# A change to a kernel

A Trainium2 kernel in Tile for eight cores. Each change is traced through the code before it is run; then its result is given, and at the end why.

## The inputs

From the reference program:

~~~python
D_MODEL = 1024
BATCH = 1
SEQ = 4096
DEPTH = 1
MIX_WIDTH = D_MODEL
CONV_WIDTH = MIX_WIDTH // 2
ATTN_HEADS = 8
HEAD_DIM = (MIX_WIDTH - CONV_WIDTH) // ATTN_HEADS
ATTN_WIDTH = ATTN_HEADS * HEAD_DIM
CONV_K = 3
DILATED_CONFIGS = ((128, 1), (512, 4), (2048, 16))
Q_BLOCK = 128
NUM_BUCKETS = 32
MAX_DISTANCE = 1024
EPS = 1e-6
NEG = -1e30
kernel_name = "hybrid_shortconv_dilated_attn_block"
_drawn_inputs = setup_float32
def setup_float32(seed: int = 0) -> dict:
    key = jax.random.key(0)
    ks = jax.random.split(key, 9)
    proj_cols = 4 * CONV_WIDTH + 4 * ATTN_WIDTH
    x = jax.random.normal(ks[0], (BATCH, SEQ, D_MODEL), jnp.float32)
    norm_w = 1.0 + 0.05 * jax.random.normal(ks[1], (D_MODEL,), jnp.float32)
    w_in = jax.random.normal(ks[2], (D_MODEL, proj_cols), jnp.float32) * D_MODEL ** -0.5
    conv_w = jax.random.normal(ks[3], (CONV_K, CONV_WIDTH), jnp.float32) * CONV_K ** -0.5
    conv_b = 0.01 * jax.random.normal(ks[4], (CONV_WIDTH,), jnp.float32)
    q_norm_w = 1.0 + 0.05 * jax.random.normal(ks[5], (HEAD_DIM,), jnp.float32)
    k_norm_w = 1.0 + 0.05 * jax.random.normal(ks[6], (HEAD_DIM,), jnp.float32)
    rel_bias = 0.5 * jax.random.normal(ks[7], (NUM_BUCKETS, ATTN_HEADS), jnp.float32)
    w_out = jax.random.normal(ks[8], (MIX_WIDTH, D_MODEL), jnp.float32) * MIX_WIDTH ** -0.5
    return {"x": x, "norm_w": norm_w, "w_in": w_in, "conv_w": conv_w, "conv_b": conv_b,
            "q_norm_w": q_norm_w, "k_norm_w": k_norm_w, "rel_bias": rel_bias, "w_out": w_out}
def setup_float32(seed=0):
    import zlib
    import numpy as np
    out = dict(_drawn_inputs(seed))
    spreads = {}
    factors = {'conv_b': 8.0, 'q_norm_w': 8.0, 'k_norm_w': 8.0, 'rel_bias': 3.227}
    for name, (base, spread) in spreads.items():
        noise = np.random.default_rng([zlib.crc32(name.encode()), seed]).standard_normal(out[name].shape)
        drawn = base * np.exp(spread * noise) if base else spread * noise
        out[name] = __import__('jax').numpy.asarray(drawn.astype(out[name].dtype))
    for name, factor in factors.items():
        out[name] = (out[name] * factor).astype(out[name].dtype)
    return out
def setup_inputs():
    return {k: jnp.asarray(v).astype(jnp.bfloat16) for k, v in setup_float32(0).items()}
~~~

## The kernel

This version passes the check below.

~~~python
import contextlib
import math
import numpy as np
import concourse.bass as bass
from concourse import mybir
F32 = mybir.dt.float32
F16 = mybir.dt.float16
BF16 = mybir.dt.bfloat16
ACT = mybir.ActivationFunctionType
ALU = mybir.AluOpType
ALL = [list(range(8))]
NEG = -1e30
EPS = 1e-6
DIL = (1, 4, 16)
def input_shard_spec():
    return {}
def _bucket(rel):
    n = np.abs(rel)
    nf = np.maximum(n, 1).astype(np.float32)
    large = 8 + (np.log(nf / np.float32(8)) / np.float32(math.log(128.0)) * np.float32(8)).astype(np.int32)
    large = np.minimum(large, 15)
    return np.where(rel > 0, 16, 0) + np.where(n < 8, n, large)
def _consts():
    onehot = np.zeros((33, 3, 512), np.float32)
    for g, d in enumerate(DIL):
        for i in range(512):
            rel = i - 255
            if abs(rel) <= 64:
                onehot[int(_bucket(np.array(rel * d))), g, i] = 1.0
            else:
                onehot[32, g, i] = NEG
    p = np.arange(128)
    sel = np.zeros((128, 40, 128), np.float32)
    s = 0
    for d in (4, 16):
        w = 128 // d
        for r in range(d):
            sel[:, s, :] = (p[None, :] % d == r) & (p[None, :] // d == p[:, None] % w)
            s += 1
    for d in (4, 16):
        w = 128 // d
        for t in range(d):
            sel[:, s, :] = (p[None, :] // w == t) & (p[None, :] % w == p[:, None] // d)
            s += 1
    msk = np.zeros((128, 40), np.float32)
    msk[:, 0:4] = p[:, None] // 32 == np.arange(4)[None]
    msk[:, 4:20] = p[:, None] // 8 == np.arange(16)[None]
    msk[:, 20:24] = p[:, None] % 4 == np.arange(4)[None]
    msk[:, 24:40] = p[:, None] % 16 == np.arange(16)[None]
    blk = np.kron(np.eye(2), np.ones((64, 64))) / 64.0
    return onehot, sel, msk, blk
def kernel(tc, ins, outs):
    nc = tc.nc
    import ml_dtypes
    from concourse.libnrt import PhysicalAddress, get_dma_mask_from_physical, logical_to_physical_core_id
    bf = ml_dtypes.bfloat16
    xf = ins["x"].rearrange("b s d -> (b s) d")
    outf = outs[0].rearrange("b s d -> (b s) d")
    onehot_np, sel_np, msk_np, blk_np = _consts()
    hm_np = np.ones((8, 8, 1), np.float32)
    hm_np[0, 0] = 0.0
    hm_np[7, 7] = 0.0
    blob_np = np.concatenate([np.eye(128), blk_np, msk_np], axis=1)
    c_blob = nc.inline_tensor(blob_np.astype(bf), name="c_blob")
    c_onehot = nc.inline_tensor(onehot_np.astype(bf).reshape(33, 1536), name="c_onehot")
    c_sel = nc.inline_tensor(sel_np.astype(bf).reshape(128, 40 * 128), name="c_sel")
    c_hm = nc.inline_tensor(hm_np, name="c_hm")
    bline = nc.dram_tensor("bline", [3, 128 * 512 + 512], BF16)
    vdram = nc.dram_tensor("vdram", [4096, 64], F16)
    KB = 1024
    ET = mybir.EngineType
    pid = nc.partition_id()
    first = pid == 0
    nc.scalar.preload_act_table_set("natural_log_exp_and_others")
    with (
        tc.sbuf_pool(name="const", bufs=1) as cp,
        tc.sbuf_pool(name="ovl", bufs=1) as op,
        tc.sbuf_pool(name="work", bufs=2) as wp,
        tc.psum_pool(name="ps", bufs=4) as pp,
        contextlib.ExitStack() as stack,
    ):
        stack.enter_context(tc.manual_schedule(engines={ET.PE, ET.Activation, ET.DVE, ET.Pool, ET.SP}))
        xs = cp.tile([128, 4, 1024], BF16, name="xs")
        def load_x(j):
            nc.sync.dma_start(out=xs[:, j, :], in_=xf[bass.ds(pid * 128 + 1024 * j, 128), :])
        load_x(0)
        load_x(1)
        zero = cp.tile([128, 512], BF16, name="zero")
        nc.vector.memset(zero[:], 0.0)
        epsb = cp.tile([128, 1], F32, name="epsb")
        nc.vector.memset(epsb[:], EPS)
        nw8 = cp.tile([8, 128], BF16, name="nw8")
        nc.scalar.dma_start(out=nw8[:], in_=ins["norm_w"].rearrange("(k p) -> k p", p=128))
        blob = cp.tile([128, 296], BF16, name="blob")
        nc.scalar.dma_start(out=blob[:], in_=c_blob[:, :])
        blk, msk = blob[:, 128:256], blob[:, 256:296]
        rb = cp.tile([33, 1], BF16, name="rb")
        nc.vector.memset(rb[:], 1.0)
        nc.gpsimd.dma_start(out=rb[0:32, :], in_=ins["rel_bias"][:, bass.ds(pid, 1)], allow_slow_non_contiguous=True)
        small = cp.tile([128, 2], BF16, name="small")
        nc.gpsimd.dma_start(out=small[0:64, 0:1], in_=ins["q_norm_w"].rearrange("(c o) -> c o", o=1))
        nc.gpsimd.dma_start(out=small[64:128, 0:1], in_=ins["k_norm_w"].rearrange("(c o) -> c o", o=1))
        onehot = op.tile([33, 3, 512], BF16, name="onehot", offset=104 * KB)
        nc.gpsimd.dma_start(out=onehot[:], in_=c_onehot.rearrange("k (g w) -> k g w", g=3))
        ident = cp.tile([128, 128], F16, name="ident")
        nc.vector.tensor_copy(out=ident[:], in_=blob[:, 0:128])
        wsrc = ins["w_in"].rearrange("(k p) c -> p k c", p=128)
        wsec = {}
        def load_sec(name, sec, off):
            wsec[name] = op.tile([128, 8, 512], BF16, name="w" + name, offset=off)
            nc.sync.dma_start(out=wsec[name][:], in_=wsrc[:, :, 512 * sec : 512 * sec + 512])
        wqk = op.tile([128, 8, 2, 512], BF16, name="wqk", offset=0)
        def load_qk(hh, k0, k1):
            for s in range(2):
                c0 = 2048 + 512 * s + 256 * hh
                nc.sync.dma_start(out=wqk[:, k0:k1, s, 256 * hh : 256 * hh + 256], in_=wsrc[:, k0:k1, c0 : c0 + 256])
        load_qk(0, 0, 4)
        load_x(2)
        load_qk(0, 4, 8)
        load_x(3)
        load_qk(1, 0, 8)
        xh = cp.tile([8, 1024], BF16, name="xh")
        nc.sync.dma_start(out=xh[0:1, :], in_=xf[bass.ds((pid * 128 + 4095) & 4095, 1), :])
        nc.sync.dma_start(out=xh[1:4, :], in_=xf[1023 : 1023 + 3072, :].rearrange("(j r) d -> j r d", j=3)[:, bass.ds(pid * 128, 1), :])
        nc.sync.dma_start(out=xh[4:7, :], in_=xf[128 : 128 + 3072, :].rearrange("(j r) d -> j r d", j=3)[:, bass.ds(pid * 128, 1), :])
        nc.sync.dma_start(out=xh[7:8, :], in_=xf[bass.ds((pid * 128 + 3200) & 4095, 1), :])
        hm = cp.tile([8, 1], F32, name="hm")
        nc.sync.dma_start(out=hm[:], in_=c_hm[bass.ds(pid, 1), :, :].rearrange("o r c -> (o r) c"))
        cwr = cp.tile([16, 128], BF16, name="cwr")
        nc.sync.dma_start(out=cwr[0:12, :], in_=ins["conv_w"].rearrange("t (b c) -> (t b) c", c=128))
        nc.sync.dma_start(out=cwr[12:16, :], in_=ins["conv_b"].rearrange("(b c) -> b c", c=128))
        load_sec("v", 6, 16 * KB)
        load_sec("u", 0, 48 * KB)
        load_sec("gc", 2, 56 * KB)
        load_sec("za", 7, 24 * KB)
        load_sec("zc", 3, 32 * KB)
        load_sec("gb", 1, 40 * KB)
        sel = cp.tile([128, 40, 128], BF16, name="sel")
        woc = cp.tile([128, 4, 1024], BF16, name="woc")
        warm = pp.tile([128, 512], F32, name="O", bufs=2)
        def dummies(n):
            for i in range(n):
                nc.tensor.matmul(warm[:], zero[:, 0:128], zero[:], start=True, stop=True, skip_group_check=True)
        dummies(14)
        nwT = cp.tile([128, 8], F32, name="nwT")
        pw = pp.tile([128, 8], BF16, name="mm", bufs=2)
        nc.tensor.transpose(pw[:], nw8[:], blob[0:8, 0:8])
        hT = op.tile([128, 8, 4, 128], F16, name="hT", offset=96 * KB)
        hTh = cp.tile([128, 8, 8], F16, name="hTh")
        vs = op.tile([128, 8, 4, 64], F16, name="vs", offset=72 * KB)
        def norm_scale(src, n):
            ss = wp.tile([128, 1], F32, name="ss", bufs=4)
            junk = wp.tile([128, 1024], BF16, name="junk", tag="X2", bufs=1)
            nc.scalar.activation(out=junk[0:n, :], in_=src, func=ACT.Square, accum_out=ss[0:n, :])
            lg = wp.tile([128, 1], F32, name="lg", bufs=4)
            nc.scalar.activation(out=lg[0:n, :], in_=ss[0:n, :], func=ACT.Ln, scale=1.0 / 1024, bias=epsb[0:n, :])
            rs = wp.tile([128, 1], F32, name="rs", bufs=4)
            nc.scalar.activation(out=rs[0:n, :], in_=lg[0:n, :], func=ACT.Exp, scale=-0.5)
            return rs
        def norm_mul(src, rs, n, act=False):
            hn = wp.tile([128, 1024], F16, name="hn", tag="hn", bufs=2)
            if act:
                nc.scalar.mul(hn[0:n, :], src, rs[0:n, :])
            else:
                nc.vector.tensor_scalar(out=hn[0:n, :], in0=src, scalar1=rs[0:n, :], scalar2=None, op0=ALU.mult)
            return hn
        def v_proj(j):
            ps = pp.tile([128, 512], F32, name="s")
            for k in range(8):
                nc.tensor.matmul(ps[:], hT[:, k, j, :], wsec["v"][:, k, :], start=(k == 0), stop=(k == 7))
            return ps
        def v_out(j, ps):
            nc.scalar.copy(out=vs[:, :, j, :], in_=ps[:].rearrange("p (h e) -> p h e", h=8))
        qkp = {}
        def qk_part(h, j0, nj, k0=0, k1=8):
            if h not in qkp:
                qkp[h] = pp.tile([128, 512], F32, name="mm", bufs=2) if h % 2 else pp.tile([128, 512], F32, name="s")
            for k in range(k0, k1):
                for s in range(2):
                    nc.tensor.matmul(qkp[h][64 * s : 64 * s + 64, 128 * j0 : 128 * j0 + 128 * nj], wqk[:, k, s, 64 * h : 64 * h + 64],
                                     hT[:, k, j0 : j0 + nj, :], start=(k == 0), stop=(k == 7))
        def transposed(j):
            pt = pp.tile([128, 8, 128], F16, name="s")
            for k in range(8):
                nc.tensor.transpose(pt[:, k, :], hns[j][:, 128 * k : 128 * k + 128], ident[:])
            return pt
        rss, hns = {}, {}
        def hT_out(j, pt):
            nc.vector.tensor_tensor(out=hT[:, :, j, :], in0=pt[:], in1=nwT[:].unsqueeze(2).to_broadcast((128, 8, 128)), op=ALU.mult)
        def stats(j, act=False):
            rss[j] = norm_scale(xs[:, j, :], 128)
            hns[j] = norm_mul(xs[:, j, :], rss[j], 128, act=act)
        stats(0)
        nc.vector.tensor_copy(out=nwT[:], in_=pw[:])
        hT_out(0, transposed(0))
        stats(1, act=True)
        dummies(3)
        for h in range(2):
            qk_part(h, 0, 1, 0, 4)
        hT_out(1, transposed(1))
        for h in range(2, 4):
            qk_part(h, 0, 1, 0, 4)
        stats(2)
        for h in range(4):
            qk_part(h, 0, 1, 4, 8)
        pt = transposed(2)
        stats(3)
        hT_out(2, pt)
        for h in range(2):
            qk_part(h, 1, 1)
        pt = transposed(3)
        for h in range(2, 4):
            qk_part(h, 1, 1)
        hT_out(3, pt)
        for h in range(4):
            qk_part(h, 2, 1)
        nrm = cp.tile([128, 1], F32, name="nrm")
        nc.vector.tensor_copy(out=nrm[:], in_=small[:, 0:1])
        nc.vector.tensor_scalar(out=nrm[0:64, :], in0=nrm[0:64, :], scalar1=0.125, scalar2=None, op0=ALU.mult)
        qks = op.tile([128, 4, 8, 128], F16, name="qks", offset=64 * KB)
        lhsb = cp.tile([33, 128], BF16, name="lhsb")
        bl = op.tile([128, 3, 512], BF16, name="bl", offset=107 * KB)
        tab = cp.tile([128, 3, 384], BF16, name="tab")
        cw = cp.tile([128, 16], F32, name="cw")
        def qk_proj(h):
            if h < 4:
                qk_part(h, 3, 1)
            else:
                qk_part(h, 0, 4)
            ps = qkp[h]
            sq = wp.tile([128, 512], BF16, name="sq", bufs=3)
            nc.scalar.activation(out=sq[:], in_=ps[:], func=ACT.Square)
            return ps, sq
        def qk_norm(h, ps, sq):
            pn = pp.tile([128, 512], F32, name="O", bufs=2)
            nc.tensor.matmul(pn[:], blk, sq[:], start=True, stop=True)
            lg = wp.tile([128, 512], F32, name="f5", tag="f5", bufs=5)
            nc.scalar.activation(out=lg[:], in_=pn[:], func=ACT.Ln, bias=epsb[:])
            rs = wp.tile([128, 512], F32, name="f5", tag="f5", bufs=5)
            nc.scalar.activation(out=rs[:], in_=lg[:], func=ACT.Exp, scale=-0.5)
            nc.vector.scalar_tensor_tensor(out=qks[:, :, h, :], in0=ps[:].rearrange("p (j t) -> p j t", j=4), scalar=nrm[:],
                                           in1=rs[:].rearrange("p (j t) -> p j t", j=4),
                                           op0=ALU.mult, op1=ALU.mult)
        def bias_line(g):
            if g == 0:
                nc.vector.tensor_copy(out=lhsb[:], in_=rb[:].to_broadcast((33, 128)))
            pb = pp.tile([128, 512], F32, name="s")
            nc.tensor.matmul(pb[:], lhsb[:], onehot[:, g, :], start=True, stop=True)
            nc.vector.tensor_copy(out=bl[:, g, :], in_=pb[:])
        pend = []
        for h in range(8):
            pend.append((h, *qk_proj(h)))
            if h in (2, 4, 6, 7):
                for _ in range(2 if h < 7 else 1):
                    qk_norm(*pend.pop(0))
            if h < 3:
                bias_line(h)
            elif h == 3:
                nc.sync.dma_start(out=bline[:, 0 : 128 * 512].rearrange("g (q w) -> q g w", w=512), in_=bl[:])
                rsh = norm_scale(xh[:], 8)
                nc.vector.tensor_tensor(out=rsh[0:8, :], in0=rsh[0:8, :], in1=hm[:], op=ALU.mult)
                hnh = norm_mul(xh[:], rsh, 8)
            elif h == 5:
                pt = pp.tile([128, 8, 8], F16, name="s")
                for k in range(8):
                    nc.tensor.transpose(pt[:, k, :], hnh[0:8, 128 * k : 128 * k + 128], ident[0:8, 0:8])
                nc.vector.tensor_tensor(out=hTh[:], in0=pt[:], in1=nwT[:].unsqueeze(2).to_broadcast((128, 8, 8)), op=ALU.mult)
            elif h == 6:
                nc.sync.dma_start(out=tab[:], in_=bline[:, 127 : 127 + 128 * 511].rearrange("g (q w) -> q g w", w=511)[:, :, 0:384])
                pw = pp.tile([128, 16], F32, name="s")
                nc.tensor.matmul(pw[:], cwr[:], ident[0:16, 0:16], start=True, stop=True)
                nc.vector.tensor_scalar(out=cw[:], in0=pw[:], scalar1=0.5, scalar2=None, op0=ALU.mult)
        NT = {0: 32, 1: 8, 2: 2}
        def tiles_of(half):
            return {
                0: [(0, 0, 16 * half + t) for t in range(16)],
                1: [(1, r, 4 * half + t) for r in range(4) for t in range(4)],
                2: [(2, r, half) for r in range(16)],
            }
        def start_of(g, pi):
            return min(max(2 * pi - 1, 0), 2 * NT[g] - 4)
        asil = cp.tile([128, 8, 2, 128], BF16, name="asil")
        pc = cp.tile([128, 4, 4, 130], BF16, name="pc")
        yc = cp.tile([128, 4, 512], BF16, name="yc")
        v4s = "p (j t) -> p j t"
        us = {}
        tcv = cp.tile([128, 4, 512], BF16, name="tcv")
        def posts(name, cb, ps):
            if name in ("za", "zc"):
                th = wp.tile([128, 512], F32, name="f5", tag="f5", bufs=5)
                out = asil[:, 2 * cb : 2 * cb + 2, :, :].rearrange("p h f t -> p (h f t)") if name == "za" else yc[:, cb, :]
                return [(1, lambda: nc.scalar.activation(out=th[:], in_=ps[:], func=ACT.Tanh, scale=0.5)),
                        (11, lambda: nc.vector.scalar_tensor_tensor(out=out, in0=th[:], scalar=1.0, in1=ps[:], op0=ALU.add, op1=ALU.mult))]
            if name == "gb":
                return [(2, lambda: nc.vector.tensor_tensor(out=yc[:, cb, :], in0=ps[:], in1=yc[:, cb, :], op=ALU.mult))]
            if name == "u":
                us[cb] = wp.tile([128, 512], F32, name="f5", tag="f5", bufs=5)
                if cb % 2:
                    return [(2, lambda: nc.scalar.copy(out=us[cb][:], in_=ps[:]))]
                return [(2, lambda: nc.vector.tensor_copy(out=us[cb][:], in_=ps[:]))]
            if name == "gc":
                return [(2, lambda: nc.vector.tensor_tensor(out=pc[:, cb, :, 1:129], in0=ps[:].rearrange(v4s, j=4),
                                                            in1=us[cb][:].rearrange(v4s, j=4), op=ALU.mult))]
        def conv(cb):
            t = wp.tile([128, 4, 128], F32, name="cv", tag="hn", bufs=2)
            nc.gpsimd.tensor_scalar(out=t[:], in0=pc[:, cb, :, 1:129], scalar1=cw[:, 4 + cb : 5 + cb], scalar2=cw[:, 12 + cb : 13 + cb],
                                    op0=ALU.mult, op1=ALU.add)
            for off, tap in ((0, 0), (2, 8)):
                t2 = wp.tile([128, 4, 128], F32, name="cv2", tag="hn", bufs=2)
                nc.gpsimd.tensor_scalar(out=t2[:], in0=pc[:, cb, :, off : off + 128], scalar1=cw[:, tap + cb : tap + cb + 1], scalar2=1.0,
                                        op0=ALU.mult, op1=ALU.mult)
                out = t[:] if off == 0 else tcv[:, cb, :].rearrange(v4s, j=4)
                nc.gpsimd.tensor_tensor(out=out, in0=t[:], in1=t2[:], op=ALU.add)
        def conv_gate(cb):
            nc.vector.tensor_tensor(out=yc[:, cb, :], in0=yc[:, cb, :], in1=tcv[:, cb, :], op=ALU.mult)
        cnt = [0]
        def projections(items):
            late = []
            def tick():
                for e in late:
                    e[0] -= 1
                for e in [e for e in late if e[0] <= 0]:
                    late.remove(e)
                    e[1]()
            for name, cb in items:
                if name == "halo":
                    ph = pp.tile([128, 2, 4, 2, 4], F32, name="O", bufs=2)
                    for s, nm_ in enumerate(("u", "gc")):
                        for c in range(4):
                            for k in range(8):
                                nc.tensor.matmul(ph[:, s, c, :, :], wsec[nm_][:, k, 128 * c : 128 * c + 128], hTh[:, k, :],
                                                 start=(k == 0), stop=(k == 7))
                            tick()
                            yield
                    uh = wp.tile([128, 4, 2, 4], F32, name="uh", bufs=1)
                    late.append([3, lambda: nc.vector.tensor_copy(out=uh[:], in_=ph[:, 0])])
                    late.append([4, lambda: nc.vector.tensor_tensor(out=pc[:, :, :, 0:130:129].rearrange("p b j s -> p b s j"), in0=ph[:, 1],
                                                                    in1=uh[:], op=ALU.mult)])
                    continue
                cnt[0] += 1
                ps = pp.tile([128, 512], F32, name=("mm", "mm", "O")[cnt[0] % 3], bufs=2)
                if name == "za":
                    for hh in range(2):
                        for k in range(8):
                            for jj in range(2):
                                c0 = 64 * (2 * cb + hh)
                                nc.tensor.matmul(ps[64 * jj : 64 * jj + 64, 256 * hh : 256 * hh + 256], wsec["za"][:, k, c0 : c0 + 64],
                                                 hT[:, k, jj::2, :], start=(k == 0), stop=(k == 7))
                            if k % 2:
                                tick()
                                if (hh, k) != (1, 7):
                                    yield
                    late += [list(e) for e in posts(name, cb, ps)]
                    yield
                    continue
                for k in range(8):
                    nc.tensor.matmul(ps[:], wsec[name][:, k, 128 * cb : 128 * cb + 128], hT[:, k, :, :], start=(k == 0), stop=(k == 7))
                    tick()
                    if k < 7:
                        yield
                late += [list(e) for e in posts(name, cb, ps)]
                yield
            while late:
                tick()
                yield
        side = projections([(nm_, c) for nm_ in ("u",) for c in range(4)] + [("halo", 0)]
                           + [(nm_, c) for nm_ in ("gc", "za", "zc", "gb") for c in range(4)])
        def run(gen, n):
            for _ in range(n):
                if next(gen, gen) is gen:
                    break
        vp = v_proj(0)
        qk_norm(*pend.pop(0))
        qkT = op.tile([128, 4096], F16, name="qkT", offset=80 * KB)
        with tc.collective(replica_groups=ALL, shared_outs=[qkT[:]], sems=1, stream="qk") as cc:
            inc = 0
            for j in range(4):
                inc += cc.remote_dma_broadcast_einops(
                    qkT[:, 1024 * j : 1024 * j + 1024].rearrange("p (r t) -> p r t", r=8), qks[:, j, :, :], remote_sem=cc.sems[0],
                    rearrange="R p S t -> S p R t")
            cc.wait_inc(cc.sems[0], inc, acquire=[qkT[:]])
        qksw = op.tile([128, 4096], F16, name="qksw", offset=88 * KB)
        nc.sync.dma_start(out=qksw[0:64, :], in_=qkT[64:128, :])
        v_out(0, vp)
        for j in range(1, 4):
            vp = v_proj(j)
            if j == 3:
                nc.scalar.dma_start(out=qksw[64:128, :], in_=qkT[0:64, :])
            v_out(j, vp)
        with tc.collective(replica_groups=ALL, shared_outs=[vdram[:, :]], sems=1, stream="v") as cc:
            inc = cc.remote_dma_broadcast_einops(
                vdram.rearrange("(j r t) e -> t r j e", j=4, r=8), vs[:], remote_sem=cc.sems[0], rearrange="R t S j e -> S t R j e")
            cc.wait_inc(cc.sems[0], inc, acquire=[vdram[:, :]])
        run(side, 17)
        nc.sync.dma_start(out=sel[:], in_=c_sel.rearrange("p (s q) -> p s q", s=40))
        nc.sync.dma_start(out=woc[:], in_=ins["w_out"][0:512, :].rearrange("(b p) n -> p b n", p=128))
        va = [qkT[:].rearrange("p (i d) -> p d i", d=d) for d in DIL]
        vb = [qksw[:].rearrange("p (i d) -> p d i", d=d) for d in DIL]
        P, NM, DN = {}, {}, {}
        def scores(half, steps):
            tl = tiles_of(half)
            for g in range(3):
                P[half, g] = op.tile([128, 16, 256], F16, name=f"P{half}{g}", offset=(((16, 8, 0), (24, 56, 48))[half][g]) * KB)
            nm = NM[half] = wp.tile([128, 3, 16], F32, name="nm")
            dn = DN[half] = wp.tile([128, 3, 16], F32, name="dn")
            for g in (2, 1, 0):
                for i0 in range(0, 16, 4):
                    banks = [pp.tile([128, 2, 256], F32, name="s") for _ in range(2)]
                    off = {}
                    for i in range(i0, i0 + 4):
                        _, r, pi = tl[g][i]
                        s = start_of(g, pi)
                        qs, ks = slice(128 * pi, 128 * pi + 128), slice(64 * s, 64 * s + 256)
                        ps = banks[i % 2][:, (i - i0) // 2, :]
                        if i % 2 == 0:
                            nc.tensor.matmul(ps, va[g][0:64, r, qs], vb[g][0:64, r, ks], start=True, stop=True)
                        else:
                            nc.tensor.matmul(ps, vb[g][64:128, r, qs], va[g][64:128, r, ks], start=True, stop=True)
                        off[i] = 128 - (128 * pi - 64 * s)
                    for i in range(i0, i0 + 4):
                        sp = wp.tile([128, 256], F32, name="sp", bufs=7)
                        nc.vector.tensor_tensor_reduce(out=sp[:], in0=banks[i % 2][:, (i - i0) // 2, :], in1=tab[:, g, off[i] : off[i] + 256], scale=-1.0,
                                                       scalar=3e38, op0=ALU.add, op1=ALU.min, accum_out=nm[:, g, i : i + 1])
                        nc.scalar.activation(out=P[half, g][:, i, :], in_=sp[:], func=ACT.Exp, scale=-1.0, bias=nm[:, g, i : i + 1],
                                             accum_out=dn[:, g, i : i + 1])
                        if i % 2:
                            steps(8 * (2 - g) + i // 2)
        vt = {}
        def load_v():
            v1o = op.tile([128, 31, 64], F16, name="v1o", offset=64 * KB)
            nc.sync.dma_start(out=v1o[:], in_=vdram[64 : 64 + 31 * 128, :].rearrange("(n p) e -> p n e", p=128))
            for n in range(31):
                vt[(0, 0, 2 * n + 1)] = v1o[:, n, :]
            v1e = op.tile([128, 4, 64], F16, name="v1e", offset=64 * KB + 3968)
            nc.sync.dma_start(out=v1e[:, 0:2, :], in_=vdram[0:256, :].rearrange("(n p) e -> p n e", p=128))
            nc.sync.dma_start(out=v1e[:, 2:4, :], in_=vdram[4096 - 256 : 4096, :].rearrange("(n p) e -> p n e", p=128))
            for i, n in enumerate((0, 2, 60, 62)):
                vt[(0, 0, n)] = v1e[:, i, :]
            v4 = op.tile([128, 15, 4, 64], F16, name="v4", offset=64 * KB + 4480)
            nc.sync.dma_start(out=v4[:, 0:8, :, :].rearrange("p n r e -> p n (r e)"), in_=vdram.rearrange("(n p r) e -> p n (r e)", p=128, r=4))
            nc.sync.dma_start(out=v4[:, 8:15, :, :].rearrange("p n r e -> p n (r e)"),
                              in_=vdram[256 : 256 + 7 * 512, :].rearrange("(n p r) e -> p n (r e)", p=128, r=4))
            for r in range(4):
                for n in range(8):
                    vt[(1, r, 2 * n)] = v4[:, n, r, :]
                for n in range(7):
                    vt[(1, r, 2 * n + 1)] = v4[:, 8 + n, r, :]
            v16 = op.tile([128, 2, 16, 64], F16, name="v16", offset=64 * KB + 12160)
            nc.sync.dma_start(out=v16[:].rearrange("p n d e -> p n (d e)"), in_=vdram.rearrange("(n p d) e -> p n (d e)", n=2, d=16))
            for n in range(2):
                for r in range(16):
                    vt[(2, r, 2 * n)] = v16[:, n, r, :]
        COM = {}
        def weights_a(half, g):
            nm, dn = NM[half], DN[half]
            if half not in COM:
                COM[half] = wp.tile([128, 3, 2, 16], F32, name="com")
            com = COM[half]
            eng = nc.gpsimd if g == 2 else nc.vector
            d, m0, s0 = ((4, 0, 0), (16, 4, 4))[g - 1]
            n = 16 // d
            st = wp.tile([128, d, 4, n], BF16, name=f"st{g}")
            for q, src in ((0, nm), (2, dn)):
                sv = src[:, g, :].rearrange("p (r n) -> p r n", n=n)
                eng.tensor_copy(out=st[:, :, q, :], in_=sv)
                eng.tensor_tensor(out=st[:, :, q + 1, :], in0=sv, in1=st[:, :, q, :], op=ALU.subtract)
            X = wp.tile([128, d, 4 * n, d], BF16, name=f"X{g}", tag=f"X{g}", bufs=1)
            eng.tensor_tensor(
                out=X[:],
                in0=st[:].rearrange("p r q n -> p r (q n)").unsqueeze(3).to_broadcast((128, d, 4 * n, d)),
                in1=msk[:, m0 : m0 + d].unsqueeze(1).unsqueeze(1).to_broadcast((128, d, 4 * n, d)),
                op=ALU.mult)
            yield
            pm = pp.tile([128, 64], F32, name="s")
            for r in range(d):
                nc.tensor.matmul(pm[:], sel[:, s0 + r, :], X[:, r, :, :].rearrange("p q t -> p (q t)"),
                                 start=(r == 0), stop=(r == d - 1))
            yield
            lo = wp.tile([128, 64], F32, name="lo")
            nc.vector.tensor_copy(out=lo[:], in_=pm[:])
            lov = lo[:].rearrange("p (a b n) -> p a b n", a=2, b=2)
            nc.vector.tensor_tensor(out=com[:, g, :, :], in0=lov[:, :, 0, :], in1=lov[:, :, 1, :], op=ALU.add)
            yield
        WG = {}
        def weights_b(half):
            nm, dn, com = NM[half], DN[half], COM[half]
            eng = nc.vector if half else nc.gpsimd
            nc.vector.tensor_copy(out=com[:, 0, 0, :], in_=nm[:, 0, :])
            nM = wp.tile([128, 16], F32, name="nM")
            nc.vector.tensor_tensor(out=nM[:], in0=com[:, 0, 0, :], in1=com[:, 1, 0, :], op=ALU.min)
            nc.vector.tensor_tensor(out=nM[:], in0=nM[:], in1=com[:, 2, 0, :], op=ALU.min)
            ew = wp.tile([128, 3, 16], F32, name="ew")
            nc.vector.tensor_tensor(out=ew[:], in0=nM[:].unsqueeze(1).to_broadcast((128, 3, 16)), in1=com[:, :, 0, :], op=ALU.subtract)
            nc.scalar.activation(out=ew[:], in_=ew[:], func=ACT.Exp)
            yield
            eng.tensor_copy(out=com[:, 0, 1, :], in_=dn[:, 0, :])
            zt = wp.tile([128, 3, 16], F32, name="zt")
            eng.tensor_tensor(out=zt[:], in0=ew[:], in1=com[:, :, 1, :], op=ALU.mult)
            zs = wp.tile([128, 16], F32, name="zs")
            eng.tensor_tensor(out=zs[:], in0=zt[:, 0, :], in1=zt[:, 1, :], op=ALU.add)
            eng.tensor_tensor(out=zs[:], in0=zs[:], in1=zt[:, 2, :], op=ALU.add)
            eng.tensor_tensor(out=zs[:], in0=zs[:], in1=zs[:], op=ALU.add)
            yield
            nc.vector.reciprocal(zs[:], zs[:])
            wg = wp.tile([128, 3, 16], F32, name="wg")
            eng.tensor_tensor(out=wg[:, 0, :], in0=ew[:, 0, :], in1=zs[:], op=ALU.mult)
            w16 = wp.tile([128, 2, 16], F16, name="w16")
            eng.tensor_tensor(out=w16[:], in0=ew[:, 1:3, :], in1=zs[:].unsqueeze(1).to_broadcast((128, 2, 16)), op=ALU.mult)
            yy = {}
            for g, d, m0, s0 in ((1, 4, 20, 20), (2, 16, 24, 24)):
                npair = 16 // d
                X = yy[g] = wp.tile([128, d, d, npair], F16, name=f"Y{g}", bufs=1)
                src = w16[:, g - 1, :].rearrange("p (n t) -> p t n", t=d)
                eng.tensor_tensor(
                    out=X[:],
                    in0=src.unsqueeze(2).to_broadcast((128, d, d, npair)),
                    in1=msk[:, m0 : m0 + d].unsqueeze(1).unsqueeze(3).to_broadcast((128, d, d, npair)),
                    op=ALU.mult)
            yield
            pm = pp.tile([128, 2, 16], F32, name="s")
            for g, d, m0, s0 in ((1, 4, 20, 20), (2, 16, 24, 24)):
                for t in range(d):
                    nc.tensor.matmul(pm[:, g - 1, :], sel[:, s0 + t, :], yy[g][:, t, :, :].rearrange("p r n -> p (r n)"),
                                     start=(t == 0), stop=(t == d - 1))
            yield
            nc.vector.tensor_copy(out=wg[:, 1:3, :], in_=pm[:])
            WG[half] = wg
            yield
        def groups_of(half):
            groups = [(0, [t0, t0 + 8, t0 + 1, t0 + 9]) for t0 in (0, 2, 4, 6)]
            groups += [(1, [4 * r, 4 * r + 2, 4 * r + 1, 4 * r + 3]) for r in range(4)]
            groups += [(2, list(range(4 * q, 4 * q + 4))) for q in range(4)]
            return groups
        units = [(half, gi) for half in range(2) for gi in range(12)]
        PTS, OS, started = {}, {}, {}
        def att_scale(u, engs):
            half, gi = units[u]
            g, idx = groups_of(half)[gi]
            wg = WG[half]
            for n, i in enumerate(idx):
                pslice, w1 = P[half, g][:, i, :], wg[:, g, i : i + 1]
                e = engs[n % len(engs)]
                if e == "P":
                    nc.gpsimd.tensor_scalar(out=pslice, in0=pslice, scalar1=w1, scalar2=1.0, op0=ALU.mult, op1=ALU.mult)
                elif e == "D":
                    nc.vector.tensor_scalar(out=pslice, in0=pslice, scalar1=w1, scalar2=None, op0=ALU.mult)
                else:
                    nc.scalar.mul(pslice, pslice, w1)
        def att_T(u):
            half, gi = units[u]
            g, idx = groups_of(half)[gi]
            pt = pp.tile([128, 4, 2, 128], F16, name="s")
            for n, i in enumerate(idx):
                for c in range(2):
                    nc.tensor.transpose(pt[:, n, c, :], P[half, g][:, i, 128 * c : 128 * c + 128], ident[:])
            PT = PTS[u] = wp.tile([128, 4, 2, 128], F16, name="PT", tag="f5", bufs=5)
            if u % 2:
                nc.vector.tensor_copy(out=PT[:], in_=pt[:])
            else:
                nc.scalar.copy(out=PT[:], in_=pt[:])
        def att_PV(u):
            half, gi = units[u]
            tl = tiles_of(half)
            g, idx = groups_of(half)[gi]
            if gi == 0:
                OS[half] = [pp.tile([128, 512], F32, name="O", bufs=2) for _ in range(2)]
                started[half] = set()
            O, PT, beg = OS[half], PTS[u], started[half]
            for n0 in (0, 2):
                for c in range(2):
                    for n in (n0, n0 + 1):
                        i = idx[n]
                        _, r, pi = tl[g][i]
                        lhs = vt[(g, r, start_of(g, pi) + 2 * c)]
                        if g == 0:
                            jj, b = i // 8, (i % 8) // 4
                            parts = [(jj, b, O[b][64 * jj : 64 * jj + 64, 128 * (i % 4) : 128 * (i % 4) + 128], slice(0, 128))]
                        elif g == 1:
                            jj, b = (i % 4) // 2, i % 2
                            parts = [(jj, b, O[b][64 * jj : 64 * jj + 64, :].rearrange("p (i d) -> p d i", d=4)[:, r, :], slice(0, 128))]
                        else:
                            parts = [(jj, b, O[b][64 * jj : 64 * jj + 64, :].rearrange("p (i d) -> p d i", d=16)[:, r, :],
                                      slice(64 * jj + 32 * b, 64 * jj + 32 * b + 32)) for b in range(2) for jj in range(2)]
                        for jj, b, o_ap, cs in parts:
                            nc.tensor.matmul(o_ap, lhs, PT[:, n, c, cs], start=((jj, b) not in beg), stop=True, skip_group_check=True)
                            beg.add((jj, b))
        def chip(arm):
            rank = arm.logical % 8
            phys = [logical_to_physical_core_id(arm.logical - rank + r, arm.node_id_4) for r in range(8)]
            pas = [PhysicalAddress.from_phys(p, node_id=arm.node_id_4) for p in phys]
            return rank, phys, pas
        YR, YA, PA, RES = {}, {}, {}, {}
        CC, GAT, exch = {}, {}, contextlib.ExitStack()
        def exchange(half):
            offs = ((80, 88, 96, 104), (0, 8, 16, 80))[half]
            GAT[half] = [op.tile([128, 7, 512], BF16, name=f"gat{half}{i}", offset=offs[i] * KB) for i in range(4)]
            YR[half] = wp.tile([128, 8, 128], BF16, name="yr", bufs=1)
            CC[half] = exch.enter_context(tc.collective(replica_groups=ALL, shared_outs=[YR[half][:]] + [g_[:] for g_ in GAT[half]], sems=5,
                                                        stream=f"x{half}"))
        def y_send(half):
            ysend = wp.tile([128, 2, 512], BF16, name="ysend", bufs=1)
            nc.scalar.copy(out=ysend[:, 0, :], in_=OS[half][0][:])
            nc.vector.tensor_copy(out=ysend[:, 1, :], in_=OS[half][1][:])
            cc, yr = CC[half], YR[half]
            inc = cc.remote_dma_broadcast_einops(yr[:], ysend[:].rearrange("p b (r t) -> p (b r) t", r=4), remote_sem=cc.sems[4],
                                                 rearrange="R p S t -> S p R t")
            cc.wait_inc(cc.sems[4], inc, acquire=[yr[:]])
        def y_gate(half):
            ya = YA[half] = wp.tile([128, 8, 128], BF16, name="ya", bufs=1)
            for b in range(2):
                nc.vector.tensor_tensor(out=ya[:, 4 * b : 4 * b + 4, :], in0=YR[half][:, 4 * b : 4 * b + 4, :],
                                        in1=asil[:, 4 * b : 4 * b + 4, half, :], op=ALU.mult)
        def o_conv(half, i, tag, jjs=(0, 1)):
            w = (512, 256)[half]
            cs = slice(w * i, w * i + w)
            for jj in jjs:
                j = 2 * half + jj
                pa = PA[half, i, jj] = pp.tile([128, 512], F32, name=tag, bufs={"mm": 2, "s": 4, "O": 2}[tag])
                if jj and half:
                    nc.tensor.matmul(pa[:, 0:w], blob[:, 0:128], xs[:, j, cs], start=True, stop=False)
                for cb in range(4):
                    nc.tensor.matmul(pa[:, 0:w], yc[:, cb, 128 * j : 128 * j + 128], woc[:, cb, cs], start=(jj * half == 0 and cb == 0), stop=False)
        def o_attn(half, i):
            if i == 0:
                RES[half] = wp.tile([128, 4, 512], BF16, name="res", bufs=1)
            w = (512, 256)[half]
            cs = slice(w * i, w * i + w)
            for h in range(8):
                for jj in range(2):
                    rows = slice(64 * jj, 64 * jj + 64)
                    nc.tensor.matmul(PA[half, i, jj][:, 0:w], YA[half][rows, h, :], woa[h // 4][rows, h % 4, cs], start=False, stop=(h == 7))
            out = [RES[0][:, 2 * i + jj, :] if half == 0 else RES[1][:, i, 256 * jj : 256 * jj + 256] for jj in range(2)]
            nc.vector.tensor_tensor(out=out[0], in0=PA[half, i, 0][:, 0:w], in1=xs[:, 2 * half, cs], op=ALU.add)
            if half:
                nc.scalar.copy(out=out[1], in_=PA[half, i, 1][:, 0:w])
            else:
                nc.vector.tensor_tensor(out=out[1], in0=PA[half, i, 1][:, 0:w], in1=xs[:, 1, cs], op=ALU.add)
        def o_send(half):
            cc, gat = CC[half], GAT[half]
            for arm in tc.SwitchCoreId([mybir.EngineType.Pool]):
                rank, phys, pas = chip(arm)
                masks = [get_dma_mask_from_physical(p, phys[0]) for p in phys]
                for i in range(4):
                    if rank:
                        cc.remote_dma(gat[i][:, rank - 1, :], RES[half][:, i, :], remote_sem=cc.sems[i], pid=pas[0].pnc, routing_id=pas[0].rid,
                                      dma_engine_mask=masks[rank])
                    else:
                        cc.wait_inc(cc.sems[i], sum(m.bit_count() for m in masks[1:]), acquire=[gat[i][:]])
            exch.close()
        def o_parts(half, i):
            if half == 0:
                return [(i % 2, slice(512 * (i // 2), 512 * (i // 2) + 512), slice(0, 512))]
            return [(2 + jj, slice(256 * i, 256 * i + 256), slice(256 * jj, 256 * jj + 256)) for jj in range(2)]
        def o_own(half, i, eng):
            for j, cs, ps in o_parts(half, i):
                eng.dma_start(out=outf[1024 * j : 1024 * j + 128, cs], in_=RES[half][:, i, ps], cond=first)
        def o_store(half, i, eng):
            for j, cs, ps in o_parts(half, i):
                eng.dma_start(out=outf[1024 * j + 128 : 1024 * j + 1024, cs].rearrange("(r p) n -> p r n", r=7), in_=GAT[half][i][:, :, ps], cond=first)
        wa = {}
        def steps0(t):
            run(side, 3)
            if t in (9, 17):
                wa[0] = weights_a(0, 2 if t == 9 else 1)
            if t in (9, 14, 16, 17, 20, 22):
                run(wa[0], 1)
            if t in (12, 15, 17, 20):
                conv((12, 15, 17, 20).index(t))
        woa = []
        def load_woa(i):
            w = op.tile([128, 4, 1024], BF16, name=f"woa{i}", offset=(32 + 8 * i) * KB)
            woa.append(w)
            for jj in range(2):
                nc.sync.dma_start(out=w[64 * jj : 64 * jj + 64, :, :],
                                  in_=ins["w_out"][512 + 256 * i : 768 + 256 * i, :].rearrange("(h p) n -> p h n", p=64))
        def steps1(t):
            run(side, 3)
            if t == 0:
                wa[2] = weights_b(0)
            if t in (0, 2, 4, 7, 8):
                run(wa[2], 1)
            if t == 8:
                wa[1] = weights_a(1, 2)
                run(wa[1], 1)
            if t in (17, 19):
                run(wa[1], 1)
            if 9 <= t < 21:
                att_scale(t - 9, "P")
            if t == 18:
                wa[3] = weights_a(1, 1)
            if t in (18, 21, 23):
                run(wa[3], 1)
            if t in (21, 23):
                att_T((t - 21) // 2)
        load_v()
        scores(0, steps0)
        scores(1, steps1)
        run(side, 999)
        load_woa(0)
        load_woa(1)
        wb = weights_b(1)
        for u in range(24):
            if u in (0, 1, 3, 5, 6):
                run(wb, 1)
            if 6 <= u < 10:
                conv_gate(u - 6)
            if 8 <= u < 20:
                att_scale(u + 4, "PDPA" if u < 11 else "DDAD")
            if u % 2 == 0:
                for v in (u + 2, u + 3):
                    if v < 24:
                        att_T(v)
            att_PV(u)
            if u == 11:
                exchange(0)
                y_send(0)
            elif u == 12:
                o_conv(0, 0, "mm")
            elif u == 13:
                o_conv(0, 1, "s", (0,))
                y_gate(0)
                o_attn(0, 0)
                o_conv(0, 1, "s", (1,))
            elif u == 14:
                o_attn(0, 1)
                o_send(0)
                for i in (0, 1):
                    o_own(0, i, nc.sync)
                for i in (0, 1):
                    o_store(0, i, nc.sync)
                for i in (2, 3):
                    o_own(0, i, nc.sync)
                o_store(0, 2, nc.sync)
                exchange(1)
        y_send(1)
        o_store(0, 3, nc.gpsimd)
        o_conv(1, 0, "mm")
        o_conv(1, 1, "s")
        y_gate(1)
        for i in range(4):
            o_attn(1, i)
            o_own(1, i, nc.scalar)
            if i < 2:
                o_conv(1, i + 2, ("s", "O")[i])
        o_send(1)
        for i in range(4):
            o_store(1, i, nc.sync)
~~~

## The check

Each version is built for the chip and then run in the instruction-level simulator with its race detector on. The run must end, and the outputs must be finite and agree with the reference within bounds. A version can fail by a data race, a semaphore race, a deadlock, NaN or inf, wrong values, a read of memory that it has not written, or a refusal by the build. The simulator fills memory that was never written with NaN and refuses most reads of bytes that still belong to an earlier tile. Tile gives a tile its slot at its first write; tiles of one tag take their slots in the order in which the code first writes them, while other ready work may be reordered; a deadlock over slots is found when the kernel is built.

## Change 1, to the kernel above

~~~diff
--- before.py
+++ after.py
@@ -133,8 +133,6 @@
         load_sec("u", 0, 48 * KB)
         load_sec("gc", 2, 56 * KB)
         load_sec("za", 7, 24 * KB)
-        load_sec("zc", 3, 32 * KB)
-        load_sec("gb", 1, 40 * KB)
         sel = cp.tile([128, 40, 128], BF16, name="sel")
         woc = cp.tile([128, 4, 1024], BF16, name="woc")
         warm = pp.tile([128, 512], F32, name="O", bufs=2)
@@ -164,9 +162,9 @@
             else:
                 nc.vector.tensor_scalar(out=hn[0:n, :], in0=src, scalar1=rs[0:n, :], scalar2=None, op0=ALU.mult)
             return hn
-        def v_proj(j):
-            ps = pp.tile([128, 512], F32, name="s")
-            for k in range(8):
+        def v_proj(j, k0=0, k1=8, ps=None):
+            ps = ps or pp.tile([128, 512], F32, name="s")
+            for k in range(k0, k1):
                 nc.tensor.matmul(ps[:], hT[:, k, j, :], wsec["v"][:, k, :], start=(k == 0), stop=(k == 7))
             return ps
         def v_out(j, ps):
@@ -225,6 +223,10 @@
         def qk_proj(h):
             if h < 4:
                 qk_part(h, 3, 1)
+            elif h == 7:
+                qk_part(h, 0, 4, 0, 4)
+                qk_norm(*pend.pop(0))
+                qk_part(h, 0, 4, 4, 8)
             else:
                 qk_part(h, 0, 4)
             ps = qkp[h]
@@ -238,9 +240,10 @@
             nc.scalar.activation(out=lg[:], in_=pn[:], func=ACT.Ln, bias=epsb[:])
             rs = wp.tile([128, 512], F32, name="f5", tag="f5", bufs=5)
             nc.scalar.activation(out=rs[:], in_=lg[:], func=ACT.Exp, scale=-0.5)
-            nc.vector.scalar_tensor_tensor(out=qks[:, :, h, :], in0=ps[:].rearrange("p (j t) -> p j t", j=4), scalar=nrm[:],
-                                           in1=rs[:].rearrange("p (j t) -> p j t", j=4),
-                                           op0=ALU.mult, op1=ALU.mult)
+            for js in (slice(0, 2), slice(2, 4)) if h == 7 else (slice(0, 4),):
+                nc.vector.scalar_tensor_tensor(out=qks[:, js, h, :], in0=ps[:].rearrange("p (j t) -> p j t", j=4)[:, js, :], scalar=nrm[:],
+                                               in1=rs[:].rearrange("p (j t) -> p j t", j=4)[:, js, :],
+                                               op0=ALU.mult, op1=ALU.mult)
         def bias_line(g):
             if g == 0:
                 nc.vector.tensor_copy(out=lhsb[:], in_=rb[:].to_broadcast((33, 128)))
@@ -250,13 +253,14 @@
         pend = []
         for h in range(8):
             pend.append((h, *qk_proj(h)))
-            if h in (2, 4, 6, 7):
-                for _ in range(2 if h < 7 else 1):
+            if h in (2, 4, 6):
+                for _ in range(2):
                     qk_norm(*pend.pop(0))
             if h < 3:
                 bias_line(h)
             elif h == 3:
                 nc.sync.dma_start(out=bline[:, 0 : 128 * 512].rearrange("g (q w) -> q g w", w=512), in_=bl[:])
+                load_sec("zc", 3, 32 * KB)
                 rsh = norm_scale(xh[:], 8)
                 nc.vector.tensor_tensor(out=rsh[0:8, :], in0=rsh[0:8, :], in1=hm[:], op=ALU.mult)
                 hnh = norm_mul(xh[:], rsh, 8)
@@ -369,30 +373,33 @@
             for _ in range(n):
                 if next(gen, gen) is gen:
                     break
-        vp = v_proj(0)
+        vp = v_proj(0, 0, 3)
         qk_norm(*pend.pop(0))
+        v_proj(0, 3, 8, vp)
         qkT = op.tile([128, 4096], F16, name="qkT", offset=80 * KB)
-        with tc.collective(replica_groups=ALL, shared_outs=[qkT[:]], sems=1, stream="qk") as cc:
-            inc = 0
+        qksw = op.tile([128, 4096], F16, name="qksw", offset=88 * KB)
+        with tc.collective(replica_groups=ALL, shared_outs=[qkT[:]], sems=2, stream="qk") as cc:
+            inc = [0, 0]
             for j in range(4):
-                inc += cc.remote_dma_broadcast_einops(
-                    qkT[:, 1024 * j : 1024 * j + 1024].rearrange("p (r t) -> p r t", r=8), qks[:, j, :, :], remote_sem=cc.sems[0],
+                inc[j // 2] += cc.remote_dma_broadcast_einops(
+                    qkT[:, 1024 * j : 1024 * j + 1024].rearrange("p (r t) -> p r t", r=8), qks[:, j, :, :], remote_sem=cc.sems[j // 2],
                     rearrange="R p S t -> S p R t")
-            cc.wait_inc(cc.sems[0], inc, acquire=[qkT[:]])
-        qksw = op.tile([128, 4096], F16, name="qksw", offset=88 * KB)
-        nc.sync.dma_start(out=qksw[0:64, :], in_=qkT[64:128, :])
+            for i in range(2):
+                cs = slice(2048 * i, 2048 * i + 2048)
+                cc.wait_inc(cc.sems[i], inc[i], acquire=[qkT[:, cs]])
+                nc.sync.dma_start(out=qksw[0:64, cs], in_=qkT[64:128, cs])
+                nc.sync.dma_start(out=qksw[64:128, cs], in_=qkT[0:64, cs])
         v_out(0, vp)
         for j in range(1, 4):
             vp = v_proj(j)
-            if j == 3:
-                nc.scalar.dma_start(out=qksw[64:128, :], in_=qkT[0:64, :])
             v_out(j, vp)
         with tc.collective(replica_groups=ALL, shared_outs=[vdram[:, :]], sems=1, stream="v") as cc:
             inc = cc.remote_dma_broadcast_einops(
                 vdram.rearrange("(j r t) e -> t r j e", j=4, r=8), vs[:], remote_sem=cc.sems[0], rearrange="R t S j e -> S t R j e")
             cc.wait_inc(cc.sems[0], inc, acquire=[vdram[:, :]])
-        run(side, 17)
+        run(side, 4)
         nc.sync.dma_start(out=sel[:], in_=c_sel.rearrange("p (s q) -> p s q", s=40))
+        load_sec("gb", 1, 40 * KB)
         nc.sync.dma_start(out=woc[:], in_=ins["w_out"][0:512, :].rearrange("(b p) n -> p b n", p=128))
         va = [qkT[:].rearrange("p (i d) -> p d i", d=d) for d in DIL]
         vb = [qksw[:].rearrange("p (i d) -> p d i", d=d) for d in DIL]
@@ -664,8 +671,8 @@
                 wa[0] = weights_a(0, 2 if t == 9 else 1)
             if t in (9, 14, 16, 17, 20, 22):
                 run(wa[0], 1)
-            if t in (12, 15, 17, 20):
-                conv((12, 15, 17, 20).index(t))
+            if t in (14, 18, 21, 23):
+                conv((14, 18, 21, 23).index(t))
         woa = []
         def load_woa(i):
             w = op.tile([128, 4, 1024], BF16, name=f"woa{i}", offset=(32 + 8 * i) * KB)
~~~

### Trace

1. The diff in order.
- The loads of `zc` (32–40 KiB) and `gb` (40–48 KiB) leave the head. `zc` moves to `h == 3`; `gb` moves to after `run(side, 4)`.
- `v_proj` gains a k range and a passed-in `ps` (tag `s`).
- `qk_proj(7)` is split at k = 4, with a `qk_norm` between the halves (tags `mm`, `O`, `f5`).
- The final multiply for h = 7 becomes two, by j pairs. The pop at `h == 7` leaves the loop.
- The q/k collective gets two semaphores, two waits, and four half-width `qksw` copies, all on the sync queue.
- `run(side, 17)` becomes `run(side, 4)`.
- The conv ticks (12, 15, 17, 20) become (14, 18, 21, 23).

2. Are `zc` and `gb` loaded under their names before use? `wsec[name]` is looked up only when `side` reaches that item. The items are u, halo, gc, za, zc, gb. The u item is the first one run, at `run(side, 4)`, and `load_sec("u", ...)` stays at the head. `zc` is assigned at `h == 3`, and `gb` just after the first four side steps. Their matmuls come more than 100 steps later. The regions 32–40 and 40–48 KiB have no earlier tenant: `wqk` ends at 16 KiB, v at 24 and za at 32. The later tenants `woa0` and `woa1` follow `run(side, 999)`. This closes.

3. Is `pend` still popped in the right order?
- h = 2 pops 0 and 1, leaving [2]. h = 4 pops 2 and 3, leaving [4]. h = 6 pops 4 and 5, leaving [6].
- `qk_proj(7)` runs while the argument of `append` is evaluated, so its pop takes 6. Then 7 is appended and popped after `v_proj(0, 0, 3)`.

All eight heads are normed exactly once.

4. Do the split accumulation groups survive? `qk_part(h, 0, 4, 0, 4)` starts at k = 0, and the second call runs k = 4..7 with `stop` at 7. The matmul between them writes `pn`, tag `O`, a different bank, so its start flag clears no bits of `qkp[7]`. The Trainium skill's PSUM page limits that clearing to one 2 KiB bank and the quadrants written. `v_proj(0, 0, 3)` then `v_proj(0, 3, 8, vp)` has the same shape, with k = 0..2 then 3..7. `ps or pp.tile(...)` depends on a tile being truthy; the printed lines define no other truth value. For slots, the `mm` order is pw, 1, 3, 5, 7 with two buffers, so 7 takes the slot of 3, which was normed at h = 4. No cycle is seen.

5. Do the two half multiplies cover `qks`? The slices 0:2 and 2:4 of j, 128 columns each, cover all four j for h = 7. The operands are one PSUM tensor, one SBUF tensor and a pointer scalar, as for the other heads.

6. Is each half of `qkT` complete before it is copied? `inc[j // 2]` pairs j = 0, 1 with columns 0..2047 and semaphore 0, and j = 2, 3 with columns 2048..4095 and semaphore 1. Each wait acquires exactly the slice that the two copies below it read. `qksw` at 88–96 KiB lies between `qkT` (80–88) and `hT` (96–104), so there is no overlap. The copies write disjoint partition halves and columns. How `wait_inc` orders the sync queue is inside unseen code; the acquired slice is the one that the copies name.

7. What does the slower side generator do to those who read its results? Count `next` calls, one per yield.
- Each u block yields for k = 0..6 and once after its posts, so 8 steps. Four blocks take steps 1–32.
- The halo item yields 2 × 4 = 8 times, steps 33–40.
- At step 41 the halo's late entries (3 and 4) are registered, then gc block 0 runs k = 0 and ticks. The halo columns of `pc` are thus written at step 44.
- gc block c occupies steps 41 + 8c to 48 + 8c. At its last step the tick comes before `late += ...`, so the entry with count 2 falls to 1 at the next step and to 0 at the one after. The writes of `pc[:, cb, :, 1:129]` are therefore emitted at steps 50, 58, 66 and 74.

8. Are the four `conv` calls emitted after those writes? `steps0(t)` is called once per odd i, with t = 0..23, and does `run(side, 3)` before `conv`. In the passing code the count at t is 17 + 3(t + 1):
- t = 12 gives 56 against 50.
- t = 15 gives 65 against 58.
- t = 17 gives 71 against 66.
- t = 20 gives 80 against 74.

In the changed code the count is 4 + 3(t + 1):
- t = 14 gives 4 + 45 = 49 against 50.
- t = 18 gives 61 against 58.
- t = 21 gives 70 against 66.
- t = 23 gives 76 against 74.

The first call is one step short.

9. Can anything else advance `side` before `conv(0)`? The only runs before that point are `run(side, 4)` and the fifteen `run(side, 3)` calls. At t = 14 the other line is `run(wa[0], 1)`, a different generator. At step 49 gc block 1 has done k = 0, and block 0's entry stands at 1. So the `tensor_tensor` that writes `pc[:, 0, :, 1:129]` comes later in the code than `conv(0)`'s read of `pc[:, 0, :, 1:129]`.

10. Who else writes those bytes? `pc` is one const tile of one buffer. Its only other writer is the halo, into columns 0 and 129 (`0:130:129`). The halo write at step 44 gives the tile its slot, so the tile exists, but columns 1..128 of block 0 hold nothing. Tile tracks dependencies in the order of the code, so the later write becomes a write after a read and cannot be moved ahead to supply the value. The first gpsimd `tensor_scalar` of `conv(0)` reads 4 × 128 elements per partition that no instruction has written. The simulator filled them with NaN.

11. Remaining places, for overlays and slots.
- `scores(1)` starts at step 76. u was last read at step 40 and gc at step 72, so `P[1,2]` (48 KiB) and `P[1,1]` (56 KiB) come after their readers in the code.
- `P[1,0]` on za (24 KiB) begins at t = 16, whose `steps1` brings the count to 127; za ends at 104.
- Tag `f5`: `PT` for u = 0 comes at t = 21 (count 142) and takes the slot of za block 3, last read at step 115. The next `PT` takes zc block 0's, last read at step 123.

These close.

12. Weighing: the collective, the split groups and the overlays hold on the printed lines. The read in `conv(0)` of `pc` block 0 before its only writer is certain on every schedule, because the order is fixed by the code. It should be met as a read of never-written memory; the NaN that follows is its consequence, so NaN is the second-ranked way it could be reported.

Verdict before the run: it reads memory that it has not written, or goes out of bounds (chance of passing: 4 in 100).

### Result

The version read memory that it had not written, or went out of bounds.

~~~text
concourse.bass_interp.WorkerFailure: Worker process crashed during simulation: 1 (exit code 1), 2 (exit code 1), 3 (exit code 1), 4 (exit code 1), 5 (exit code 1), 6 (exit code 1), 7 (exit code 1), 8 (exit code 1)
Worker 1 raised RuntimeError: Attempt to read data for sbuf tensor pc_706 (id: 84) accessed memory that's uninitialized
(The other workers' errors are in this exception's `raised`, and on stderr.)
~~~

## Trying a fix

Steps 8 to 10 found this: pc_706 in the message is `pc`, which `conv(0)` reads at t = 14, at side count 49, while block 0 is written at 50. The repair must put the call after that write; the next tick does so and keeps `run(side, 4)`.

~~~diff
--- before.py
+++ after.py
@@ -672,6 +672,6 @@
             if t in (9, 14, 16, 17, 20, 22):
                 run(wa[0], 1)
-            if t in (14, 18, 21, 23):
-                conv((14, 18, 21, 23).index(t))
+            if t in (15, 18, 21, 23):
+                conv((15, 18, 21, 23).index(t))
         woa = []
         def load_woa(i):
~~~

At t = 15 the side count is 52, past the write at 50. The other calls stay at 61, 70 and 76 against 58, 66 and 74, and the halo columns are written at 44. No tile, slot order or space total changes. The remaining risk is a fault hidden behind the early stop, such as a race around the halved `qksw` copies or their two semaphores; the acquired slices match the copies, so this weighs little. Chance of passing: 91 in 100.

The patched version passed the check.

The pass confirms that the later tick for `conv(0)` cures the fault, and it shows no second fault behind the early stop; the patched version was not run on a chip. All the change's other parts stay, its last three conv ticks included; what is given up is the first tick, 14. The margins left are 2, 3, 4 and 2 steps. No other printed place needs the same mend.

## Why change 1 failed

The deciding order is in the code: Tile takes dependencies in emission order, which fixes which write a read can see. A write emitted after a read can only wait for it. The passing kernel was protected only by its count, which stood 6 steps past the write at the first conv tick; the head start of 17 steps made that margin.

A chip would be harmed (not run): `conv(0)` would take whatever the SBUF held into `tcv`, `yc` and the output.

The trace in hindsight. Steps 7 to 9 decided it. Recounted, 49, 61, 70 and 76 stand against 50, 58, 66 and 74, and so do the passing counts 56, 65, 71 and 80.

Step 11 is false in "u was last read at step 40": the halo runs `("u", "gc")` in turn, so u ends at step 36 and gc's halo part at 40. The closure holds, since `scores(1)` begins at 76. The step's 127 for `P[1,0]` is the count after the side steps of `steps1(16)`; the first two writes of `P[1,0]` are emitted before that call, at count 124, still past za's end at 104.

Step 6 rested on unseen `wait_inc` code. `wait_inc` itself, as called here, executes nothing and holds no queue; this core's later reads and writes of the acquired slice wait for the count, which supports the step.

The patched version's pass settles, for the simulator, the split groups, the two semaphores and the moved loads, which it keeps.

To carry over. When a change alters how far a step-driven generator has advanced, recount in steps every consumer placed at a fixed tick against the step at which its producer's delayed entry is emitted; a margin of one step decides whether the read precedes its only write.
